# A change to a kernel

A Trainium2 kernel in Tile. Each change is traced through the code before it is run; then its result is given, and at the end why.

## The inputs

From the reference program:

~~~python
D_MODEL = 1024
BATCH = 1
SEQ = 256
DEPTH = 2
N_MIXERS = 2
SSM_EXPAND = 2
D_INNER = SSM_EXPAND * D_MODEL
HEAD_DIM = 64
N_SSM_HEADS = D_INNER // HEAD_DIM
N_GROUPS = 4
HEADS_PER_GROUP = N_SSM_HEADS // N_GROUPS
D_STATE = 128
SSM_CONV = 4
CONV_DIM = D_INNER + 2 * N_GROUPS * D_STATE
IN_PROJ_DIM = 2 * D_INNER + 2 * N_GROUPS * D_STATE + N_SSM_HEADS
CHUNK = 128
CF_KERNEL = 31
N_MEM = 256
XA_HEADS = 4
XA_HEAD_DIM = D_MODEL // XA_HEADS
D_FF = 2816
FFN_CONV = 3
EPS = 1e-6
_first_inputs = first_inputs
_narrow_inputs = first_inputs
PLE_DIM = 256
D_FF_2 = 4 * D_MODEL
NORM_EPS = 1e-6
ROPE_THETA = 500000.0
ROPE_FRACTION = 4
Q_BLOCK = 128
SB_HEADS = 8
SB_HEAD_DIM = 64
DIFF_HEADS = 4
DIFF_HEAD_DIM = 64
DIFF_V_DIM = 2 * DIFF_HEAD_DIM
SB_WIDTH = SB_HEADS * SB_HEAD_DIM
DIFF_QK_WIDTH = DIFF_HEADS * 2 * DIFF_HEAD_DIM
DIFF_V_WIDTH = DIFF_HEADS * DIFF_V_DIM
EVEN_IN_WIDTH = 3 * SB_WIDTH + 2 * DIFF_QK_WIDTH + DIFF_V_WIDTH
MOBA_HEADS = 16
MOBA_BLOCK = 256
def setup_inputs(seed=0):
    out = dict(first_inputs(seed))
    for name, value in second_inputs(seed + 1).items():
        if name != "x":
            out[name + "_2"] = value
    for name, value in third_inputs(seed + 2).items():
        if name != "x":
            out[name + "_3"] = value
    return out
def setup_inputs(seed=0):
    import zlib
    import numpy as np
    out = dict(_drawn_inputs(seed))
    spreads = {}
    factors = {'diff_lam_q1_2': 3.185,
     'diff_lam_k1_2': 2.752,
     'diff_lam_q2_2': 4.681,
     'diff_lam_k2_2': 3.238,
     'ple_norm_2': 2.827,
     'attn_norm_w_3': 4.043,
     'hg_lower_bound_3': 3.491,
     'hg_out_norm_w_3': 5.549,
     'mla_q_norm_w_3': 8.0,
     'mla_kv_norm_w_3': 8.0,
     'ffn_norm_w_3': 3.725,
     'router_group_b_3': 31.192,
     'router_expert_b_3': 8.0,
     'final_norm_w_3': 7.839}
    for name, (base, spread) in spreads.items():
        noise = np.random.default_rng([zlib.crc32(name.encode()), seed]).standard_normal(out[name].shape)
        drawn = base * np.exp(spread * noise) if base else spread * noise
        out[name] = __import__('jax').numpy.asarray(drawn.astype(out[name].dtype))
    for name, factor in factors.items():
        out[name] = (out[name] * factor).astype(out[name].dtype)
    return out
~~~

## The kernel

This version passes the check below. Parts that the changes do not touch are left out, as marked.

~~~python
import math
from contextlib import ExitStack
import numpy as np
import concourse.bass as bass
import concourse.tile as tile
from concourse import mybir
F32 = mybir.dt.float32
F32R = mybir.dt.float32r
BF16 = mybir.dt.bfloat16
I32 = mybir.dt.int32
U8 = mybir.dt.uint8
AF = mybir.ActivationFunctionType
OP = mybir.AluOpType
AX = mybir.AxisListType
PSUM = bass.MemoryType.PSUM
P = 128
T = 256
D = 1024
KD = 8
EPS = 1e-6
NEG = -30000.0
def phase(f):
    def g(self, *a, **kw):
        outer = self.sp
        with self.tc.tile_pool(name=self.nm(f.__name__), bufs=1, reuse_waits="tile") as sp:
            self.sp = sp
            r = f(self, *a, **kw)
        self.sp = outer
        return r
    return g
class Net:
    def __init__(self, tc, ctx, ins):
        self.tc = tc
        self.nc = tc.nc
        self.I = ins
        pool = lambda name, **kw: ctx.enter_context(tc.tile_pool(name=name, bufs=1, **kw))
        self.cp = pool("cp")
        self.pp = pool("pp", space=PSUM)
        self.sp = None
        self.uid = 0
        self.fillers = []
    def dense_pools(self, ctx):
        pool = lambda name: ctx.enter_context(self.tc.tile_pool(name=name, bufs=1))
        self.wp, self.bp, self.gp = pool("wp"), pool("bp"), pool("gp")
    def moe_pools(self, ctx):
        pool = lambda name: ctx.enter_context(self.tc.tile_pool(name=name, bufs=1, reuse_waits="tile"))
        self.ep, self.bp, self.gp = pool("ep"), pool("mb"), pool("mg")
        self.NBIG, self.NW4 = 2, 3
    def nm(self, s):
        self.uid += 1
        return f"{s}_{self.uid}"
    def const(self, shape, dt, name):
        return self.cp.tile(shape, dt, tag=name, name=name)
    def big(self, shape, dt=F32, name="b"):
        return self.bp.tile(shape, dt, tag="b", name=self.nm(name), bufs=self.NBIG)
    def small(self, shape, dt=F32, tag="s", bufs=2):
        return self.sp.tile(shape, dt, tag=tag, name=self.nm(tag), bufs=bufs)
    def w4(self, shape, dt=F32):
        return self.gp.tile(shape, dt, tag="w4", name=self.nm("w4"), bufs=self.NW4)
    def w2(self, shape, dt=F32):
        return self.gp.tile(shape, dt, tag="w2", name=self.nm("w2"), bufs=self.NW2)
    def w1(self, shape, dt=F32):
        return self.gp.tile(shape, dt, tag="w1", name=self.nm("w1"), bufs=self.NW1)
    def tiny(self, n, tag="t", bufs=8):
        return self.gp.tile([P, n], F32, tag=f"{tag}{n}", name=self.nm(tag), bufs=bufs)
    def junk(self, n):
        return self.gp.tile([P, 512], BF16, tag="junk", name=self.nm("junk"), bufs=2)[:, :n]
    def psum(self, name="ps", tag="ps"):
        return self.pp.tile([P, 512], F32, tag=tag, name=self.nm(name), bufs=4)
    NBIG = 9
    NRAW = 3
    NHL = 3
# ... lines 73 to 75 left out
    def setup(self):
        nc = self.nc
        ones = self.ones = self.const([P, P], F32, "ones")
        nc.gpsimd.memset(ones, 1.0)
        def sel(name, dt, base, cm, step, op, fill_in, fill_out):
            t = self.const([P, P], F32, name + "_f")
            nc.gpsimd.memset(t, fill_in)
            nc.gpsimd.affine_select(out=t, in_=t, compare_op=op, fill=fill_out, base=base,
                                    pattern=[[step, P]], channel_multiplier=cm)
            if dt == F32:
                return t
            u = self.const([P, P], dt, name)
            nc.gpsimd.tensor_copy(u, t)
            return u
# ... lines 90 to 112 left out
        base = self.ncols = getattr(self, "ncols", 0)
# ... lines 114 to 133 left out
    def col(self, name, i, n=1):
        t, off = self.cols[name]
        return t[:, off + i:off + i + n]
    def bcast(self, ap, n=D, tag="bc", bufs=2):
        t = self.w4([P, n]) if n == D else self.small([P, n], F32, tag, bufs)
        self.nc.scalar.dma_start(t, ap.partition_broadcast(P))
        return t
    def chunk(self, parts):
        nc = self.nc
        raw = self.wp.tile([P, 2048], F32, tag="raw", name=self.nm("raw"), bufs=self.NRAW)
        hi = self.wp.tile([P, 2048], F32R, tag="hi", name=self.nm("hi"), bufs=self.NHL)
        lo = self.wp.tile([P, 2048], F32R, tag="lo", name=self.nm("lo"), bufs=self.NHL)
# ... lines 146 to 156 left out
    def mm3(self, out, a, b, start, stop):
        nc = self.nc
        nc.tensor.matmul(out, a[0], b[0], start=start, stop=False)
        nc.tensor.matmul(out, a[0], b[1], start=False, stop=False)
        nc.tensor.matmul(out, a[1], b[0], start=False, stop=stop)
    def gemm_b_chunk(self, xT, views, kn, n, by_tile=False, tag="ga"):
        ps = self.psum("gb", tag)
        out = ps.rearrange("p (j t) -> p j t", t=T)
        hi, lo = views
        for c in ((slice(0, P), slice(P, T)) if by_tile else (slice(0, T),)):
            for j in range(n // P):
                for k in range(kn):
                    w = (hi[:, k, j * P:(j + 1) * P], lo[:, k, j * P:(j + 1) * P])
                    self.mm3(out[:, j, c], w, (xT[0][:, k, c], xT[1][:, k, c]), k == 0, k == kn - 1)
        return out
    def col_chunk(self, xT, w, c0, by_tile=False, tag="ga"):
        views, = self.chunk([self.w_cols(w, c0, 256)])
        return self.gemm_b_chunk(xT, views, 8, 256, by_tile, tag)
    def w_cols(self, w, c0, n):
        return w[:, c0:c0 + n].rearrange("(k p) n -> p k n", p=P)
    def w_rows(self, w, k0, kn):
        return w[k0 * P:(k0 + kn) * P, :].rearrange("(k p) n -> p k n", p=P)
    def gemm_a_acc(self, acc, views, xT, xk, kn, first, last, tts=(0, 1)):
        hi, lo = views
        nh = len(acc[0])
        w = hi.shape[2] // nh
        for tt in tts:
            for k in range(kn):
                for h in range(nh):
                    x = tuple(t[:, xk + k, tt * P:(tt + 1) * P] for t in xT)
                    ww = tuple(t[:, k, h * w:(h + 1) * w] for t in (hi, lo))
                    self.mm3(acc[tt][h][:, :w], x, ww, first and k == 0, last and k == kn - 1)
    def gemm_a(self, w, xT, K, after=None):
        acc = [[self.psum("acc", "ga") for _ in range(2)] for _ in range(2)]
        self.gemm_a_rows(acc, w, [(k, xT, k) for k in range(0, K, 2)])
        return acc
# ... lines 193 to 205 left out
    def gemm_a_cols(self, w, xT, K, c0, n, tag="ga"):
        kn = min(K, 2048 // n)
        acc = [[self.psum("ac", tag)] for _ in range(2)]
        for k in range(0, K, kn):
            views, = self.chunk([w[k * P:(k + kn) * P, c0:c0 + n].rearrange("(k p) n -> p k n", p=P)])
            self.gemm_a_acc(acc, views, xT, k, kn, k == 0, k + kn >= K)
        return [a[0] for a in acc]
    def split(self, src, hi, lo, scale=None):
        nc = self.nc
        if scale is None:
            nc.scalar.copy(hi, src)
            nc.vector.tensor_sub(lo, src, hi.bitcast(F32))
        else:
            nc.scalar.activation(hi, src, AF.Copy, scale=scale)
            nc.vector.scalar_tensor_tensor(out=lo, in0=src, scalar=scale, in1=hi.bitcast(F32),
                                           op0=OP.mult, op1=OP.subtract)
    def pair(self, name, kn=KD):
        n = kn // 8
        assert kn == 8
        return (self.big([P, kn, T], F32R, name + "h"), self.big([P, kn, T], F32R, name + "l"))
    def rstd(self, parts, n=1):
        nc = self.nc
        v, r = self.tiny(n, "var"), self.tiny(n, "rstd")
        if len(parts) == 1:
            nc.vector.tensor_scalar_add(v, parts[0], EPS)
        else:
            nc.vector.scalar_tensor_tensor(out=v, in0=parts[0], scalar=EPS, in1=parts[1],
                                           op0=OP.add, op1=OP.add)
        nc.gpsimd.tensor_tensor(out=r, in0=v, in1=self.mhalf[:, :n], op=OP.pow)
        return r
    def normed_tile(self, X, tt, g, out=None):
        nc = self.nc
        parts = []
        for h in range(2):
            c = slice(h * 512, (h + 1) * 512)
            ss = self.tiny(1)
            if h == 0:
                nc.scalar.activation(self.junk(512), X[:, tt, c], AF.Square, scale=1.0 / 32, accum_out=ss)
            else:
                nc.vector.scalar_tensor_tensor(out=self.junk(512), in0=X[:, tt, c], scalar=1.0 / D, in1=X[:, tt, c],
                                               op0=OP.mult, op1=OP.mult, accum_out=ss)
            parts.append(ss)
        r = self.rstd(parts)
        xn = self.w4([P, D]) if out is None else out
        for h in range(2):
            c = slice(h * 512, (h + 1) * 512)
            nc.vector.scalar_tensor_tensor(out=xn[:, c], in0=X[:, tt, c], scalar=r, in1=g[:, c],
                                           op0=OP.mult, op1=OP.mult)
        return xn
    def norm_T(self, X, g_ap, finish=None):
        g = self.bcast(g_ap)
        dst = self.pair("xT")
        for tt in range(2):
            if finish is not None:
                finish(tt)
            self.tile_T(self.normed_tile(X, tt, g), 8, dst, tt)
        return dst
    def tile_T(self, x, kn, dst, tt, k0=0):
        nc = self.nc
        for k in range(0, kn, 4):
            w = min(4, kn - k)
            ps = self.psum("tp").rearrange("p (j t) -> p j t", t=P)
            for j in range(w):
                nc.tensor.transpose(ps[:, j], x[:, (k + j) * P:(k + j + 1) * P], self.ident)
            o = tuple(t[:, k0 + k:k0 + k + w, tt * P:(tt + 1) * P] for t in dst)
            self.split(ps[:, :w], *o)
# ... lines 272 to 286 left out
    def post_norm(self, acc, g_ap, X, pre=None):
# ... lines 288 to 308 left out
    def fill(self, n=99):
        for _ in range(min(n, len(self.fillers))):
            self.fillers.pop(0)()
    def mem_kv(self, i):
        nc = self.nc
        w = self.I["xa_kv_w"][i]
        st = {}
        def start():
            M = self.big([P, 2, D], F32, "mem")
            nc.scalar.dma_start(M, self.I["mem"][0].rearrange("(t p) d -> p t d", p=P))
            st["m"] = self.norm_T(M, self.I["xa_mem_g"][i])
            self.kv[i] = (self.big([P, 8, T], F32, "kT"), self.big([P, 2, D], F32, "v"))
        def keys(c):
            if c == 0:
                start()
            nc.vector.tensor_copy(self.kv[i][0][:, 2 * c:2 * c + 2], self.col_chunk(st["m"], w, c * 256, tag="ps"))
        def values(c):
            ps = self.gemm_a_cols(w, st["m"], 8, D + c * 256, 256, "ps")
            for tt in range(2):
                nc.scalar.copy(self.kv[i][1][:, tt, c * 256:(c + 1) * 256], ps[tt][:, :256])
        self.fillers += [lambda c=c: keys(c) for c in range(4)] + [lambda c=c: values(c) for c in range(4)]
    @phase
    def ssm(self, X):
# ... lines 332 to 370 left out
        def conv(ps, ch, out):
            acc, th = self.w1([P, T]), self.w1([P, T])
            wt = lambda k: hw[:, k * 24 + ch:k * 24 + ch + 1]
            nc.scalar.activation(acc, ps, AF.Identity, bias=hw[:, 96 + ch:97 + ch], scale=wt(3))
            for s in range(1, 4):
                nc.vector.scalar_tensor_tensor(out=acc[:, s:], in0=ps[:, :T - s], scalar=wt(3 - s),
                                               in1=acc[:, s:], op0=OP.mult, op1=OP.add)
            nc.scalar.activation(th, acc, AF.Tanh)
            nc.vector.scalar_tensor_tensor(out=out, in0=th, scalar=1.0, in1=acc, op0=OP.add, op1=OP.mult)
        h8 = lambda a: a.rearrange("p (h d) -> p h d", d=64)
        Y = [self.big([P, 2, D], F32, "Y") for _ in range(2)]
        BC = self.big([P, 8, T], F32, "BC")
# ... lines 383 to 410 left out
        CB = self.w4([P, 2, 4, P])
# ... lines 412 to 418 left out
        for g in range(4):
# ... lines 420 to 425 left out
            for c in range(2):
                py = self.psum("y")
                for q in range(2):
                    pseg = self.psum("seg").rearrange("p (h i) -> p h i", i=P)
                    E = self.w2([P, 4, P])
# ... lines 431 to 459 left out
        acc = [[self.psum("acc", "ga") for _ in range(2)] for _ in range(2)]
        def yT(k):
            t = tuple(self.w2([P, 2, T], F32R) for _ in range(2))
            return self.transposed([Y[k // 8][:, tt, (k % 8) * P:(k % 8 + 2) * P] for tt in range(2)], 2,
                                   lambda j: self.col("ssm_norm_g", k + j), t)
# ... lines 465 to 478 left out
        nm = self.small([P, nh], F32, f"nm{nh}", 4)
# ... lines 480 to 518 left out
        acc = self.gemm_a(I["xa_o_w"][i], oT, 8)
# ... lines 520 to 526 left out
        acc = [[self.psum("acc", "ga") for _ in range(2)] for _ in range(2)]
# ... lines 528 to 549 left out
    def ffn(self, acc, up, w, n):
        ready = {0: up(0)}
        def x(c):
            if c + 1 < n:
                ready[c + 1] = up(c + 1)
            return ready.pop(c)
        self.gemm_a_rows(acc, w, [(2 * c, lambda c=c: x(c), 0) for c in range(n)])
    @phase
    def conformer(self, X, finish):
# ... lines 559 to 562 left out
        U = self.big([P, 8, T], F32, "U")
# ... lines 564 to 573 left out
        NPE = 8
# ... lines 575 to 604 left out
        acc = self.gemm_a(I["cf_pw2_w"][0], sT, 8)
        b = self.bcast(I["cf_pw2_b"][0])
        m = [[self.w2([P, 512]) for _ in range(2)] for _ in range(2)]
        done = self.post_norm(m, I["norm_g"][1, 1], X)
        def last(tt):
            for h in range(2):
                nc.vector.tensor_add(m[tt][h], acc[tt][h], b[:, h * 512:(h + 1) * 512])
            done(tt)
        return last
    def rope_tables(self, pos, inv, nf, tag):
        nc = self.nc
        pi_ = self.const([P, 2], I32, tag + "_pi")
        nc.gpsimd.dma_start(pi_, pos[0].rearrange("(t p) -> p t", p=P))
        pf = self.const([P, 2], F32, tag + "_pf")
        nc.vector.tensor_copy(pf, pi_)
        iv = self.const([P, nf], F32, tag + "_iv")
        nc.gpsimd.dma_start(iv, inv.partition_broadcast(P))
        ang = self.const([P, 2, nf], F32, tag + "_ang")
        for tt in range(2):
            nc.vector.tensor_scalar_mul(ang[:, tt], iv, pf[:, tt:tt + 1])
        c1 = 6.28125
        c2 = float(np.float32(np.round((2 * math.pi - c1) * 2 ** 21) / 2 ** 21))
        c3 = 2 * math.pi - c1 - c2
        magic = 1.5 * 2 ** 23
        out = []
        for nm, sh in (("cos", 0.25), ("sin", 0.0)):
            n = self.const([P, 2, nf], F32, tag + nm + "n")
            r = self.const([P, 2, nf], F32, tag + nm)
            nc.vector.tensor_scalar(out=n, in0=ang, scalar1=1 / (2 * math.pi), scalar2=sh, op0=OP.mult, op1=OP.add)
            nc.vector.tensor_scalar_add(n, n, magic)
            nc.vector.tensor_scalar_add(n, n, -magic)
            src = ang
            for c in (c1, c2, c3):
                nc.vector.scalar_tensor_tensor(out=r, in0=n, scalar=-c, in1=src, op0=OP.mult, op1=OP.add)
                src = r
            if sh:
                nc.vector.tensor_scalar_add(r, r, math.pi / 2)
            nc.vector.tensor_scalar(out=r, in0=r, scalar1=3.1415925, scalar2=-3.1415925, op0=OP.min, op1=OP.max)
            nc.scalar.activation(r, r, AF.Sin)
            out.append(r)
        return out
# ... lines 646 to 660 left out
    def masks2(self):
        nc = self.nc
        def sel(name, dt, base, cm, step, op, fill_in, fill_out):
            t = self.small([P, P], F32, "selt", 1)
            nc.gpsimd.memset(t, fill_in)
            nc.gpsimd.affine_select(out=t, in_=t, compare_op=op, fill=fill_out, base=base,
                                    pattern=[[step, P]], channel_multiplier=cm)
            u = self.const([P, P], dt, name)
            nc.gpsimd.tensor_copy(u, t)
            return u
# ... lines 671 to 676 left out
    def a_cols_to(self, w, xT, K, c0, n, dst):
        for c in range(0, n, 512):
            ps = self.gemm_a_cols(w, xT, K, c0 + c, 512)
            for tt in range(2):
                self.nc.scalar.copy(dst[:, tt, c:c + 512], ps[tt])
    def tok_to_ch(self, x, nb, dst):
        for b in range(0, nb, 2):
            ps = self.psum("tc").rearrange("p (j t) -> p j t", t=T)
            for j in range(2):
                for tt in range(2):
                    self.nc.tensor.transpose(ps[:, j, tt * P:(tt + 1) * P], x[:, tt, (b + j) * P:(b + j + 1) * P],
                                             self.ident)
            self.nc.vector.tensor_copy(dst[:, b:b + 2], ps)
# ... lines 690 to 695 left out
        nm = self.small([P, 2], F32, "cnm", 4)
# ... lines 697 to 705 left out
    def causal_scores(self, terms):
        nc = self.nc
        sc = self.psum("sc")
        n = len(terms)
        for tt, (a, b) in enumerate(((0, 128), (128, 384))):
            for i, (q, k) in enumerate(terms):
                nc.tensor.matmul(sc[:, a:b], q[:, tt * P:(tt + 1) * P], k[:, 0:b - a], start=i == 0, stop=False)
            nc.tensor.matmul(sc[:, b - 128:b], self.identb, self.m_causal, start=False, stop=True)
        return sc
    def probs_T(self, p):
        nc = self.nc
        ps = self.psum("pT")
        for a in range(3):
            nc.tensor.transpose(ps[:, a * P:(a + 1) * P], p[:, a * P:(a + 1) * P], self.ident)
        pT = self.w2([P, 384])
        nc.vector.tensor_copy(pT, ps[:, :384])
        return pT
    def causal_out_T(self, out, v, pT):
        nc = self.nc
        nc.tensor.matmul(out, v[:, 0], pT[:, 0:256], start=True, stop=False, skip_group_check=True)
        nc.tensor.matmul(out[:, 128:256], v[:, 1], pT[:, 256:384], start=False, stop=True, skip_group_check=True)
    @phase
    def even_mixer(self, X, finish):
# ... lines 729 to 751 left out
        V = self.big([P, 2, D], F32, "abv")
# ... lines 753 to 822 left out
        acc = self.gemm_a(I["ab_w_out_2"][0], mT, 8)
        return self.add_acc(X, acc)
    def add_acc(self, X, acc):
        def finish(tt):
            for h in range(2):
                c = slice(h * 512, (h + 1) * 512)
                self.nc.vector.tensor_add(X[:, tt, c], acc[tt][h], X[:, tt, c])
        return finish
    @phase
    def odd_mixer(self, X, finish):
# ... lines 833 to 837 left out
        V = self.big([P, 2, D], F32, "mv")
        oT = self.pair("moT")
        def project(c):
            for dst, c0 in ((qT, 0), (kT, D)):
                t = self.w4([P, 2, 512])
                self.a_cols_to(w, xT, 8, c0 + c * 512, 512, t)
                for tt in range(2):
                    self.rope(t[:, tt].rearrange("p (h d) -> p h d", d=64), 8, 8, cos[:, tt], sin[:, tt])
                self.tok_to_ch(t, 4, dst[:, 4 * c:4 * c + 4])
            self.a_cols_to(w, xT, 8, 2 * D + c * 512, 512, V[:, :, c * 512:(c + 1) * 512])
        def heads(hp):
            o = self.psum("o")
            for e in range(2):
                r0 = e * 64
                sc = self.causal_scores([(qT[r0:r0 + 64, hp], kT[r0:r0 + 64, hp])])
                p, r = self.causal_probs(sc, 0.125)
                for tt, (a, b) in enumerate(((0, 128), (128, 384))):
                    nc.vector.tensor_scalar_mul(p[:, a:b], p[:, a:b], r[:, tt:tt + 1])
                pT = self.probs_T(p)
                c = slice((2 * hp + e) * 64, (2 * hp + e + 1) * 64)
                self.causal_out_T(o[r0:r0 + 64, 0:256], V[:, :, c], pT)
            self.split(o[:, 0:256], oT[0][:, hp], oT[1][:, hp])
# ... lines 860 to 865 left out
        acc = self.gemm_a(I["moba_w_out_2"][0], oT, 8)
# ... lines 867 to 871 left out
        acc = [[self.psum("acc", "ga") for _ in range(2)] for _ in range(2)]
        def up(c):
            ps = self.col_chunk(xT, I["w_ff1_2"][i], c * 256, c == 0, "ps")
            r = self.w2([P, 2, T])
            nc.scalar.activation(r, ps, AF.Relu)
            hid = tuple(self.w2([P, 2, T], F32R) for _ in range(2))
            s = self.w2([P, 2, T])
            nc.vector.tensor_mul(s, r, r)
            self.split(s, *hid)
            return hid
# ... lines 882 to 884 left out
    def ple(self, X, i, finish):
# ... lines 886 to 888 left out
        nc.scalar.dma_start(pt, I["p_2"][i, 0].rearrange("(t p) d -> p t d", p=P))
        pT = tuple(self.w2([P, 2, T], F32R) for _ in range(2))
        self.transposed([pt[:, 0], pt[:, 1]], 2, None, pT)
        acc = [[self.psum("acc", "ga") for _ in range(2)] for _ in range(2)]
# ... lines 893 to 897 left out
        acc = self.gemm_a(I["ple_gate_2"][i], xT, 8)
        def last(tt):
            for h in range(2):
                c = slice(h * 512, (h + 1) * 512)
                g = self.w2([P, 512])
                nc.scalar.activation(g, acc[tt][h], AF.Sigmoid)
                nc.vector.tensor_mul(g, g, pp[:, tt, c])
                nc.vector.tensor_add(X[:, tt, c], X[:, tt, c], g)
        return last
    def final_norm(self, X, g_ap, finish=None):
        nc = self.nc
        g = self.bcast(g_ap)
        def last(tt):
            if finish is not None:
                finish(tt)
            self.normed_tile(X, tt, g, X[:, tt])
        return last
    def hgrn(self, xT, w, beside):
        nc, I = self.nc, self.I
        NH = 8
# ... lines 918 to 929 left out
        V = self.big([P, 2, D], F32, "hv")
# ... lines 931 to 948 left out
        Pm = [[self.w2([P, 4, P]) for _ in range(2)] for _ in range(2)]
        def products(kq_l, kq_r, m, hg, first=False):
            for tt in range(2):
                ps = self.psum("hp").rearrange("p (h t) -> p h t", t=P)
                for h in range(4):
                    nc.tensor.matmul(ps[:, h], kq_l[:, h, tt * P:(tt + 1) * P], kq_r[:, h, tt * P:(tt + 1) * P],
                                     start=True, stop=True)
                mask = self.hgmask[:, m:m + 1].to_broadcast([P, 4, P])
                if first:
                    nc.vector.memset(Pm[hg][tt], 0.0)
                nc.vector.copy_predicated(Pm[hg][tt], mask, ps)
        halves = lambda t, m: t.rearrange("p h (n a r) -> p (h n) a r", a=2, r=m)
        for hg in range(2):
            s = slice(hg * 4, hg * 4 + 4)
# ... lines 963 to 972 left out
            for lv, m in enumerate((32, 16, 8, 4, 2)):
                kq = self.w4([P, 4, T])
                o2, b2 = halves(kq, m), halves(b[:, s], m)
                n = o2.shape[1]
                ref = b2[:, :, 0, m - 1:m].to_broadcast([P, n, m])
                nc.gpsimd.tensor_sub(o2[:, :, 0], ref, b2[:, :, 0])
                nc.vector.tensor_sub(o2[:, :, 1], b2[:, :, 1], ref)
                nc.scalar.activation(kq, kq, AF.Exp)
                nc.gpsimd.tensor_mul(o2[:, :, 0], o2[:, :, 0], halves(k[:, s], m)[:, :, 0])
                nc.vector.tensor_mul(o2[:, :, 1], o2[:, :, 1], halves(q[:, s], m)[:, :, 1])
                products(kq, kq, lv, hg)
        G = beside()
# ... lines 985 to 988 left out
        for hg in range(2):
            s = slice(hg * 4, hg * 4 + 4)
            kd = self.w4([P, 4, T])
            v = lambda t: t.rearrange("p h (c r) -> p (h c) r", r=64)
            bb = v(b[:, s])
            nc.vector.tensor_sub(v(kd), bb[:, :, 63:64].to_broadcast([P, 16, 64]), bb)
# ... lines 995 to 1003 left out
        S = [self.w4([P, D]) for _ in range(3)]
        for c in range(3):
            r0, tt = (c % 2) * 64, c // 2
            for hg in range(2):
# ... lines 1008 to 1012 left out
                if c == 0:
                    nc.scalar.copy(S[0][:, hg * 512:(hg + 1) * 512], ps)
                else:
                    for h in range(4):
                        cc = slice((hg * 4 + h) * P, (hg * 4 + h + 1) * P)
# ... lines 1018 to 1020 left out
        O = kdT
        hv = lambda t: t.rearrange("p (h d) -> p h d", d=P)
        for tt in range(2):
            for hg in range(2):
# ... lines 1025 to 1042 left out
            nc.vector.tensor_mul(O[:, tt], O[:, tt], G[:, tt])
        return self.transposed([O[:, 0], O[:, 1]], 8, lambda k: self.col("hg_out_norm_w_3", 0), self.pair("oaT"))
    hgrn = phase(hgrn)
    @phase
    def mla(self, xT, w):
# ... lines 1048 to 1064 left out
        cT = {}
        for nm, c0, n, g in (("q", 0, 384, "mla_q_norm_w_3"), ("kv", 384, 256, "mla_kv_norm_w_3")):
            for tt in range(2):
                ss = self.tiny(1)
# ... lines 1069 to 1071 left out
                nc.vector.tensor_scalar_mul(v, v, r)
            cT[nm] = tuple((self.w4 if n > 256 else self.w2)([P, n // P, T], F32R) for _ in range(2))
            self.transposed([cc[0][:, c0:c0 + n], cc[1][:, c0:c0 + n]], n // P, lambda k, g=g: self.col(g, k), cT[nm])
        qn, kn, V = (self.big([P, 8, T], F32, n) for n in ("qn", "kn", "mlv"))
        V = V.rearrange("p a t -> p (a t)").rearrange("p (t d) -> p t d", t=2)
        qp = self.w4([P, 2, 512])
        for hp in range(4):
# ... lines 1079 to 1086 left out
            for tt in range(2):
                o = pp[:, tt * P:(tt + 1) * P].rearrange("p (j d) -> p j d", j=2)
                for k in range(3):
                    ww = tuple(t[:, k].rearrange("p (j d) -> p j d", j=2)[:, :, 128:192] for t in (hi, lo))
                    self.mm3(o, tuple(t[:, k, tt * P:(tt + 1) * P] for t in cT["q"]), ww, k == 0, k == 2)
                nc.scalar.copy(qp[:, tt, hp * P:(hp + 1) * P], pp[:, tt * P:(tt + 1) * P])
        for tt in range(2):
# ... lines 1094 to 1096 left out
        for g in range(2):
# ... lines 1098 to 1106 left out
            for tt in range(2):
                pv = self.psum("ukv")
                for k in range(2):
                    ww = tuple(t[:, k].rearrange("p (j d) -> p j d", j=4)[:, :, 128:256] for t in (hi, lo))
                    self.mm3(pv.rearrange("p (j d) -> p j d", j=4),
                             tuple(t[:, k, tt * P:(tt + 1) * P] for t in cT["kv"]), ww, k == 0, k == 1)
                nc.scalar.copy(V[:, tt, g * 512:(g + 1) * 512], pv)
        oT = self.pair("obT")
# ... lines 1115 to 1126 left out
    def masks3(self):
        nc = self.nc
        self.hgmask = self.const([P, 7, P], U8, "hgmask")
        t = self.w4([P, 7, P])
        nc.gpsimd.dma_start(t, self.I["hgmask"].rearrange("l s t -> s l t"))
        nc.gpsimd.tensor_copy(self.hgmask, t)
        self.cmask = self.const([P, T], F32, "cmask")
        nc.gpsimd.memset(self.cmask, 1.0)
        nc.gpsimd.memset(self.cmask.rearrange("p (c r) -> p c r", r=64)[:, :, 0:1], 0.0)
    @phase
    def mix3(self, X, finish):
# ... lines 1138 to 1142 left out
        def beside():
# ... lines 1144 to 1150 left out
            G = self.big([P, 2, D], F32, "G")
# ... lines 1152 to 1164 left out
        acc = self.gemm_a(I["w_out_3"][0], y, 8)
        return self.add_acc(X, acc)
    def first_max(self, e, n, iota, tag):
        nc = self.nc
        sm = lambda k: self.small([P, k], F32, f"fm{tag}{k}", 2)
        m = sm(1)
        nc.vector.reduce_max(m, e, axis=AX.X)
        c = self.small([P, n], F32, f"fc{tag}", 2)
        nc.vector.tensor_scalar(out=c, in0=e, scalar1=m, scalar2=-1000.0, op0=OP.is_ge, op1=OP.mult)
        nc.vector.scalar_tensor_tensor(out=c, in0=c, scalar=1000.0, in1=iota[:, :n], op0=OP.add, op1=OP.add)
        i = self.small([P, 1], F32, f"fi{tag}", 2)
        nc.vector.tensor_reduce(out=i, in_=c, axis=AX.X, op=OP.min)
        oh = self.small([P, n], F32, f"fo{tag}", 2)
        nc.vector.tensor_scalar(out=oh, in0=iota[:, :n], scalar1=i, scalar2=None, op0=OP.is_equal)
        return oh, i, m
    @phase
    def router(self, X):
        nc, I = self.nc, self.I
        iota = self.iota
        g = self.bcast(I["ffn_norm_w_3"][0])
        xn = [self.normed_tile(X, tt, g) for tt in range(2)]
        for tt in range(2):
            self.split(xn[tt], self.ht[0][:, tt], self.ht[1][:, tt])
        hT = tuple(self.ep.tile([P, 2048], F32R, tag="ew", name=self.nm("hT"), bufs=self.NEW)
                   .rearrange("p (k t) -> p k t", k=8) for _ in range(2))
        for tt in range(2):
            self.tile_T(xn[tt], 8, hT, tt)
        rw = self.small([P, 8, 72], F32, "rw", 1)
        nc.scalar.dma_start(rw[:, :, 0:8], self.w_cols(I["router_group_w_3"][0], 0, 8))
        nc.scalar.dma_start(rw[:, :, 8:72], self.w_cols(I["router_expert_w_3"][0], 0, 64))
        rh, rl = (self.small([P, 8, 72], F32R, f"rw{e}", 1) for e in "hl")
        self.split(rw, rh, rl)
        rb = self.small([P, 72], F32, "rb", 1)
        nc.scalar.dma_start(rb[:, 0:8], I["router_group_b_3"][0].partition_broadcast(P))
        nc.scalar.dma_start(rb[:, 8:72], I["router_expert_b_3"][0].partition_broadcast(P))
        A = self.small([P, 2, 64], F32, "A", 1)
        for tt in range(2):
            ps = self.psum("lg")[:, :72]
            for k in range(8):
                self.mm3(ps, tuple(t[:, k, tt * P:(tt + 1) * P] for t in hT), (rh[:, k], rl[:, k]), k == 0, k == 7)
            L = self.small([P, 72], F32, "L", 2)
            nc.vector.tensor_add(L, ps, rb)
            s1 = lambda n: self.small([P, 1], F32, n, 2)
            ohg, gi, gm = self.first_max(L[:, 0:8], 8, iota, "g")
            ngm = s1("ngm")
            nc.vector.tensor_scalar_mul(ngm, gm, -1.0)
# ... lines 1211 to 1218 left out
            nc.vector.reduce_sum(es, pr.rearrange("p g e -> p e g"), axis=AX.X)
            oh1, i1, m1 = self.first_max(es, 8, iota, "a")
            es2 = self.small([P, 8], F32, "es2", 2)
            nc.vector.scalar_tensor_tensor(out=es2, in0=oh1, scalar=-1e30, in1=es, op0=OP.mult, op1=OP.add)
            oh2, i2, m2 = self.first_max(es2, 8, iota, "b")
            nm1 = s1("nm1")
            nc.vector.tensor_scalar_mul(nm1, m1, -1.0)
# ... lines 1226 to 1243 left out
            for j, i in enumerate((i1, i2)):
                e = s1(f"ei{j}")
                nc.vector.scalar_tensor_tensor(out=e, in0=gi, scalar=8.0, in1=i, op0=OP.mult, op1=OP.add)
                w = s1(f"ew{j}")
                nc.vector.tensor_mul(w, pw[j], den)
                o = self.small([P, 64], F32, f"oe{j}", 2)
                nc.vector.tensor_scalar(out=o, in0=iota[:, :64], scalar1=e, scalar2=None, op0=OP.is_equal)
                oe.append((o, w))
            nc.vector.tensor_add(A[:, tt], oe[0][0], oe[1][0])
            nc.vector.tensor_scalar_mul(self.wgt[:, tt], oe[0][0], oe[0][1])
            nc.vector.scalar_tensor_tensor(out=self.wgt[:, tt], in0=oe[1][0], scalar=oe[1][1], in1=self.wgt[:, tt],
                                           op0=OP.mult, op1=OP.add)
        tri_lt = self.small([P, P], F32, "tri_lt", 1)
        nc.vector.tensor_sub(tri_lt, self.tri_le, self.ident)
        ps = self.psum("pos")
        nc.tensor.matmul(ps[:, 0:64], tri_lt, A[:, 0], start=True, stop=True)
        nc.tensor.matmul(ps[:, 64:128], self.ones, A[:, 0], start=True, stop=False)
# ... lines 1261 to 1263 left out
        pv = ps[:, 0:128].rearrange("p (t e) -> p t e", t=2)
        nc.vector.scalar_tensor_tensor(out=self.pos, in0=pv, scalar=1.0, in1=A, op0=OP.add, op1=OP.mult)
        nc.vector.tensor_scalar_add(self.pos, self.pos, -1.0)
        cnt, nb = self.small([P, 64], F32, "cnt", 1), self.small([P, 64], F32, "nb", 1)
        nc.vector.tensor_copy(cnt, ps[:, 128:192])
        nc.vector.tensor_scalar(out=nb, in0=cnt, scalar1=64.5, scalar2=None, op0=OP.is_ge)
        for th in (128.5, 192.5):
            nc.vector.scalar_tensor_tensor(out=nb, in0=cnt, scalar=th, in1=nb, op0=OP.is_ge, op1=OP.add)
        inc = self.small([P, 64], F32, "inc", 1)
        nc.vector.tensor_tensor_scan(out=inc, data0=self.ones[:, :64], data1=nb, initial=0.0, op0=OP.mult, op1=OP.add)
        done = self.small([P, 8, 64], F32, "done", 1)
        nc.vector.tensor_tensor(out=done, in0=inc[:, None, :].to_broadcast([P, 8, 64]),
                                in1=iota[:, :8, None].to_broadcast([P, 8, 64]), op=OP.is_le)
        nc.vector.reduce_sum(self.ovf[:, 0:8], done, axis=AX.X)
        nc.vector.tensor_tensor(out=done, in0=done, in1=nb[:, None, :].to_broadcast([P, 8, 64]), op=OP.mult)
        off = self.ovf[:, 8:16]
        nc.vector.reduce_sum(off, done, axis=AX.X)
        nc.vector.tensor_sub(off, iota[:, :8], off)
        nc.vector.tensor_scalar(out=off, in0=off, scalar1=1.0, scalar2=64.0, op0=OP.add, op1=OP.mult)
        oi = self.small([P, 16], F32, "oi", 1)
        nc.vector.tensor_scalar_min(oi[:, 0:8], self.ovf[:, 0:8], 63.0)
        nc.vector.tensor_copy(oi[:, 8:9], inc[:, 63:64])
        nc.vector.tensor_copy(self.ovi[:, 0:9], oi[:, 0:9])
    def expert_weights(self, pool, e):
        nc, I = self.nc, self.I
        src = []
        for n in ("expert_w1_3", "expert_w3_3"):
            w = I[n][0, e]
            src += [w[c * 512:(c + 1) * 512, :].rearrange("(k p) n -> p k n", p=P) for c in range(2)]
        w = I["expert_w2_3"][0, e]
        src += [w[c * 256:(c + 1) * 256, :].rearrange("(k p) n -> p k n", p=P) for c in range(2)]
        return src
    def ew_tile(self, ap):
        t = self.ep.tile([P, 2048], F32, tag="ew", name=self.nm("ew"), bufs=self.NEW)
        v = t.rearrange("p (k n) -> p k n", k=ap.shape[1])
        self.nc.sync.dma_start(v, ap)
        return v
    NEW = 14
    def expert_block(self, acc, ws, posx, wgtx, base, first, last):
        nc = self.nc
        n = len(ws)
        N = n * 64
        oh = self.small([P, 2, n, 64], F32R, f"oh{n}", 2)
        ow = self.small([P, 2, n, 64], F32, f"ow{n}", 2)
        for tt in range(2):
            nc.vector.tensor_tensor(out=oh[:, tt], in0=posx(tt), in1=base, op=OP.is_equal)
            nc.vector.tensor_tensor(out=ow[:, tt], in0=oh[:, tt].bitcast(F32), in1=wgtx(tt), op=OP.mult)
        fl = lambda t: t.rearrange("p n s -> p (n s)")
        xg = self.small([P, 8, N], F32, f"xg{n}", 2)
        for kk in range(2):
            ps = self.psum("xg").rearrange("p (k s) -> p k s", k=4)
            for k in range(4):
                o = ps[:, k, :N]
                c = slice((kk * 4 + k) * P, (kk * 4 + k + 1) * P)
                for tt in range(2):
                    for e in range(2):
                        nc.tensor.matmul(o, self.ht[e][:, tt, c], fl(oh[:, tt]), start=tt == 0 and e == 0,
                                         stop=tt == 1 and e == 1)
            nc.scalar.copy(xg[:, kk * 4:kk * 4 + 4], ps[:, :, :N])
        pt = self.psum("ow").rearrange("p (t s) -> p t s", t=4)
        for tt in range(2):
            nc.tensor.transpose(pt[:N, tt, :P], fl(ow[:, tt]), self.ident)
        owT = self.small([P, 2, P], F32, f"owT{n}", 2)
        nc.vector.tensor_copy(owT[:N], pt[:N, 0:2])
        H = [self.psum("h1"), self.psum("h3")]
        for m in range(2):
            for c in range(2):
                w = [self.ew_tile(s[2 * m + c]) for s in ws]
                for k in range(4):
                    for e in range(n):
                        nc.tensor.matmul(H[m][e * 64:(e + 1) * 64], xg[:, c * 4 + k, e * 64:(e + 1) * 64], w[e][:, k],
                                         start=c == 0 and k == 0, stop=c == 1 and k == 3, skip_group_check=True)
        hid = self.small([P, 512], F32, "hid", 2)
        nc.scalar.activation(hid[:N], H[0][:N], AF.Silu)
        nc.vector.tensor_mul(hid[:N], H[1][:N], hid[:N])
        pt = self.psum("hT").rearrange("p (f s) -> p f s", f=4)
        for f in range(4):
            nc.tensor.transpose(pt[:, f, :N], hid[:N, f * P:(f + 1) * P], self.ident[:N, :N])
        hT = self.small([P, 4, N], F32, f"hT{n}", 2)
        nc.vector.tensor_copy(hT, pt[:, :, :N])
        Y = [self.psum("y0"), self.psum("y1")]
        for c in range(2):
            w = [self.ew_tile(s[4 + c]) for s in ws]
            for k in range(2):
                for h in range(2):
                    for e in range(n):
                        nc.tensor.matmul(Y[h][e * 64:(e + 1) * 64], hT[:, c * 2 + k, e * 64:(e + 1) * 64],
                                         w[e][:, k, h * 512:(h + 1) * 512],
                                         start=c == 0 and k == 0, stop=c == 1 and k == 1, skip_group_check=True)
        y = self.small([P, D], F32, "y", 2)
        for h in range(2):
            c = slice(h * 512, (h + 1) * 512)
            (nc.scalar.copy if h == 0 else nc.vector.tensor_copy)(y[:N, c], Y[h][:N])
        for tt in range(2):
            for h in range(2):
                nc.tensor.matmul(acc[tt][h], owT[:N, tt], y[:N, h * 512:(h + 1) * 512], start=first, stop=last)
    def moe_setup(self):
        nc = self.nc
        ii = self.const([P, 64], I32, "iotai")
        nc.gpsimd.iota(ii, pattern=[[1, 64]], base=0, channel_multiplier=0)
        self.iota = self.const([P, 64], F32, "iota")
        nc.vector.tensor_copy(self.iota, ii)
        self.pos = self.const([P, 2, 64], F32, "pos")
        self.wgt = self.const([P, 2, 64], F32, "wgt")
        self.ovf = self.const([P, 16], F32, "ovf")
        self.ovi = self.const([P, 16], I32, "ovi")
    @phase
    def moe(self, X):
        nc = self.nc
        acc = [[self.psum("moe", "ga") for _ in range(2)] for _ in range(2)]
        base = self.iota[:, None, :].to_broadcast([P, 2, 64])
        for p in range(32):
            e0 = 2 * p
            view = lambda t: (lambda tt: t[:, tt, e0:e0 + 2, None].to_broadcast([P, 2, 64]))
            self.expert_block(acc, [self.expert_weights(None, e0 + i) for i in range(2)], view(self.pos),
                              view(self.wgt), base, p == 0, p == 31)
        return self.add_acc(X, acc)
    @phase
    def moe_overflow(self, X):
        nc, tc = self.nc, self.tc
        n = nc.values_load(self.ovi[0:1, 8:9], min_val=0, max_val=8)
        with tc.For_i(0, n, 1) as i:
            e = nc.values_load(self.ovi[0:1, bass.ds(i, 1)], engines=[mybir.EngineType.SP], min_val=0, max_val=63)
            col = self.small([P, 2], F32, "ocol", 1)
            nc.vector.tensor_copy(col[:, 0:1], self.ovf[:, bass.ds(i, 1)])
            nc.vector.tensor_copy(col[:, 1:2], self.ovf[:, bass.ds(i + 8, 1)])
            ohe = self.small([P, 64], F32, "ohe", 1)
            nc.vector.tensor_scalar(out=ohe, in0=self.iota, scalar1=col[:, 0:1], scalar2=None, op0=OP.is_equal)
            pe, we = self.small([P, 2], F32, "pe", 1), self.small([P, 2], F32, "we", 1)
            for tt in range(2):
                junk = self.small([P, 64], F32, "ojunk", 1)
                for src, dst in ((self.pos, pe), (self.wgt, we)):
                    nc.vector.scalar_tensor_tensor(out=junk, in0=src[:, tt], scalar=1.0, in1=ohe, op0=OP.mult,
                                                   op1=OP.mult, accum_out=dst[:, tt:tt + 1])
            base = self.small([P, 64], F32, "obase", 1)
            nc.vector.tensor_scalar(out=base, in0=self.iota, scalar1=col[:, 1:2], scalar2=None, op0=OP.add)
            acc = [[self.psum("moe", "ga") for _ in range(2)] for _ in range(2)]
            view = lambda t: (lambda tt: t[:, tt:tt + 1, None].to_broadcast([P, 1, 64]))
            self.expert_block(acc, [self.expert_weights(None, e)], view(pe), view(we), base[:, None, :], True, True)
            finish = self.add_acc(X, acc)
            finish(0)
            finish(1)
    def network(self, out):
        nc, tc = self.nc, self.tc
        X = self.const([P, 2, D], F32, "X")
        nc.sync.dma_start(X, self.I["x"][0].rearrange("(t p) d -> p t d", p=P))
        with ExitStack() as ctx:
            self.dense_pools(ctx)
            self.setup()
            self.load_cols(COLS)
            self.masks2()
            self.rope2 = self.rope_tables(self.I["positions_2"], self.I["inv8"], 8, "r2")
            self.rope3 = self.rope_tables(self.I["positions_3"], self.I["inv32"], 32, "r3")
            self.masks3()
            self.moe_setup()
            self.kv = [None, None]
            self.mem_kv(0)
            f = self.ssm(X)
            f = self.xattn(X, 0, f)
            self.mem_kv(1)
            f = self.conv_ffn(X, 0, f)
            f = self.conformer(X, f)
            f = self.xattn(X, 1, f)
            f = self.conv_ffn(X, 1, f)
            for i in range(2):
                f = (self.odd_mixer if i else self.even_mixer)(X, f)
                f = self.relu2_mlp(X, i, f)
                f = self.ple(X, i, f)
            f = self.final_norm(X, self.I["final_norm_2"], f)
            f = self.mix3(X, f)
            f(0)
            f(1)
        with ExitStack() as ctx:
            self.moe_pools(ctx)
            self.ht = self.pair("ht")
            self.ht = tuple(t.rearrange("p a t -> p (a t)").rearrange("p (t d) -> p t d", t=2) for t in self.ht)
            self.router(X)
            f = self.moe(X)
            f(0)
            f(1)
            self.moe_overflow(X)
            f = self.final_norm(X, self.I["final_norm_w_3"])
            for tt in range(2):
                f(tt)
                nc.sync.dma_start(out[0, tt * P:(tt + 1) * P, :], X[:, tt])
COLS = ["ssm_conv_w", "ssm_conv_b", "ssm_norm_g", "cf_pw1_b", "cf_dw_w", "cf_dw_b", "cf_ln_g", "cf_ln_b",
        "ffn_conv_w", "ffn_conv_b", "diff_subln_2", "hg_lower_bound_3", "hg_out_norm_w_3", "mla_q_norm_w_3", "mla_kv_norm_w_3"]
def shape_constants():
    s, t = np.arange(P)[:, None], np.arange(P)[None, :]
    mask = np.zeros((7, P, P), np.float32)
    for i, m in enumerate((32, 16, 8, 4, 2, 1)):
        mask[i] = (s // (2 * m) == t // (2 * m)) & (s % (2 * m) < m) & (t % (2 * m) >= m)
    mask[6] = s == t
    f = np.float32
    return {
        "inv8": (f(500000.0) ** (-(np.arange(0, 16, 2, dtype=f) / f(16)))).astype(f),
        "inv32": (f(10000.0) ** (-np.arange(32, dtype=f) / f(32))).astype(f),
        "hgmask": mask,
    }
def build(inputs):
    import concourse.bacc as bacc
    nc = bacc.Bacc("TRN2", target_bir_lowering=False, num_devices=1)
    arrays, aps = {}, {}
    for name, a in {**inputs, **shape_constants()}.items():
        a = np.ascontiguousarray(a)
        arrays[f"in_{name}_dram"] = a
        aps[name] = nc.dram_tensor(f"in_{name}_dram", a.shape, mybir.dt.from_np(a.dtype), kind="ExternalInput").ap()
    out = nc.dram_tensor("out_0_dram", (1, T, D), F32, kind="ExternalOutput").ap()
    with tile.TileContext(nc) as tc, ExitStack() as ctx:
        Net(tc, ctx, aps).network(out)
    return nc, arrays
def kernel(**inputs):
    from concourse.bass_utils import run_bass_kernel_spmd
    nc, arrays = build(inputs)
    r = run_bass_kernel_spmd(nc, [arrays], core_ids=[0])
    return r.results[0]["out_0_dram"]
~~~

## The check

Each version is built for the chip and then run in the instruction-level simulator with its race detector on. The run must end, and the outputs must be finite and agree with the reference within bounds. A version can fail by a data race, a semaphore race, a deadlock, NaN or inf, wrong values, a read of memory that it has not written, or a refusal by the build. The simulator fills memory that was never written with NaN and refuses most reads of bytes that still belong to an earlier tile. Tile gives a tile its slot at its first write; tiles of one tag take their slots in the order in which the code first writes them, while other ready work may be reordered; a deadlock over slots is found when the kernel is built.

## Change 1, to the kernel above

~~~diff
--- before.py
+++ after.py
@@ -1284,6 +1284,7 @@
         nc.vector.tensor_scalar_min(oi[:, 0:8], self.ovf[:, 0:8], 63.0)
         nc.vector.tensor_copy(oi[:, 8:9], inc[:, 63:64])
         nc.vector.tensor_copy(self.ovi[:, 0:9], oi[:, 0:9])
+        nc.vector.tensor_copy(self.cnti, cnt)
     def expert_weights(self, pool, e):
         nc, I = self.nc, self.I
         src = []
@@ -1293,15 +1294,19 @@
         w = I["expert_w2_3"][0, e]
         src += [w[c * 256:(c + 1) * 256, :].rearrange("(k p) n -> p k n", p=P) for c in range(2)]
         return src
-    def ew_tile(self, ap):
+    def ew_tile(self, ap, cond=None):
         t = self.ep.tile([P, 2048], F32, tag="ew", name=self.nm("ew"), bufs=self.NEW)
         v = t.rearrange("p (k n) -> p k n", k=ap.shape[1])
-        self.nc.sync.dma_start(v, ap)
+        if cond is None:
+            self.nc.sync.dma_start(v, ap)
+        else:
+            self.nc.sync.dma_start(v, ap, cond=cond, bounds_check="skip_entire_dma")
         return v
     NEW = 14
-    def expert_block(self, acc, ws, posx, wgtx, base, first, last):
+    def expert_block(self, acc, ws, posx, wgtx, base, first, last, conds=None):
         nc = self.nc
         n = len(ws)
+        conds = conds or [None] * n
         N = n * 64
         oh = self.small([P, 2, n, 64], F32R, f"oh{n}", 2)
         ow = self.small([P, 2, n, 64], F32, f"ow{n}", 2)
@@ -1328,7 +1333,7 @@
         H = [self.psum("h1"), self.psum("h3")]
         for m in range(2):
             for c in range(2):
-                w = [self.ew_tile(s[2 * m + c]) for s in ws]
+                w = [self.ew_tile(s[2 * m + c], q) for s, q in zip(ws, conds)]
                 for k in range(4):
                     for e in range(n):
                         nc.tensor.matmul(H[m][e * 64:(e + 1) * 64], xg[:, c * 4 + k, e * 64:(e + 1) * 64], w[e][:, k],
@@ -1343,7 +1348,7 @@
         nc.vector.tensor_copy(hT, pt[:, :, :N])
         Y = [self.psum("y0"), self.psum("y1")]
         for c in range(2):
-            w = [self.ew_tile(s[4 + c]) for s in ws]
+            w = [self.ew_tile(s[4 + c], q) for s, q in zip(ws, conds)]
             for k in range(2):
                 for h in range(2):
                     for e in range(n):
@@ -1359,14 +1364,16 @@
                 nc.tensor.matmul(acc[tt][h], owT[:N, tt], y[:N, h * 512:(h + 1) * 512], start=first, stop=last)
     def moe_setup(self):
         nc = self.nc
-        ii = self.const([P, 64], I32, "iotai")
+        tile_ = lambda shape, dt, name: self.gp.tile(shape, dt, tag=name, name=name, bufs=1)
+        ii = tile_([P, 64], I32, "iotai")
         nc.gpsimd.iota(ii, pattern=[[1, 64]], base=0, channel_multiplier=0)
-        self.iota = self.const([P, 64], F32, "iota")
-        nc.vector.tensor_copy(self.iota, ii)
-        self.pos = self.const([P, 2, 64], F32, "pos")
-        self.wgt = self.const([P, 2, 64], F32, "wgt")
-        self.ovf = self.const([P, 16], F32, "ovf")
-        self.ovi = self.const([P, 16], I32, "ovi")
+        self.iota = tile_([P, 64], F32, "iota")
+        nc.gpsimd.tensor_copy(self.iota, ii)
+        self.pos = tile_([P, 2, 64], F32, "pos")
+        self.wgt = tile_([P, 2, 64], F32, "wgt")
+        self.ovf = tile_([P, 16], F32, "ovf")
+        self.ovi = tile_([P, 16], I32, "ovi")
+        self.cnti = tile_([P, 64], I32, "cnti")
     @phase
     def moe(self, X):
         nc = self.nc
@@ -1375,8 +1382,12 @@
         for p in range(32):
             e0 = 2 * p
             view = lambda t: (lambda tt: t[:, tt, e0:e0 + 2, None].to_broadcast([P, 2, 64]))
+            conds = None
+            if p >= 2:
+                conds = [nc.values_load(self.cnti[0:1, e0 + i:e0 + i + 1], engines=[mybir.EngineType.SP],
+                                        min_val=0, max_val=T) > 0 for i in range(2)]
             self.expert_block(acc, [self.expert_weights(None, e0 + i) for i in range(2)], view(self.pos),
-                              view(self.wgt), base, p == 0, p == 31)
+                              view(self.wgt), base, p == 0, p == 31, conds)
         return self.add_acc(X, acc)
     @phase
     def moe_overflow(self, X):
@@ -1415,7 +1426,6 @@
             self.rope2 = self.rope_tables(self.I["positions_2"], self.I["inv8"], 8, "r2")
             self.rope3 = self.rope_tables(self.I["positions_3"], self.I["inv32"], 32, "r3")
             self.masks3()
-            self.moe_setup()
             self.kv = [None, None]
             self.mem_kv(0)
             f = self.ssm(X)
@@ -1435,6 +1445,7 @@
             f(1)
         with ExitStack() as ctx:
             self.moe_pools(ctx)
+            self.moe_setup()
             self.ht = self.pair("ht")
             self.ht = tuple(t.rearrange("p a t -> p (a t)").rearrange("p (t d) -> p t d", t=2) for t in self.ht)
             self.router(X)
~~~

### Trace

1. The diff, hunk by hunk.
- `router`: adds a VectorE copy of `cnt` (fp32 [128, 64], SBUF) into `self.cnti` (int32).
- `ew_tile`: the SP-queue DMA into a tag "ew" tile (pool "ep", `NEW = 14` slots, [128, 2048] fp32) can carry `cond` and `bounds_check="skip_entire_dma"`.
- `expert_block`: takes `conds`, one per expert.
- w1/w3 loads pass the expert's condition.
- w2 loads pass the same condition.
- `moe_setup`: `iotai`, `iota`, `pos`, `wgt`, `ovf`, `ovi` move from pool "cp" to `self.gp`; `cnti` is new; the `iota` cast moves from VectorE to GpSimd.
- `moe`: for `p >= 2`, two SP `values_load` of `cnti[0, e0 + i]`, compared with `> 0`.
- `network`: `moe_setup()` moves from the dense section to just after `moe_pools(ctx)`.

2. The moved setup. Does a name get used before it exists? After `moe_pools`, `self.gp` is pool "mg", which stays open through `router`, `moe`, `moe_overflow` and the last `final_norm`. The printed readers of `self.iota`, `pos`, `wgt`, `ovf` and `ovi` are those phases only, all called after the new position. Parts of the dense phases and of `router` are left out and are not guessed at. Per partition the moved tiles are 256 + 256 + 512 + 512 + 64 + 64 bytes, plus 256 for `cnti`: 1920 bytes. "cp" shrinks by 1664 of them, so the MoE section grows by about 256 bytes.

3. GpSimd `iota` then GpSimd `tensor_copy(self.iota, ii)`. Both operands are in SBUF, legal for an engine with no PSUM access. The Trainium skill, "GPSIMD Engine Reference", warns that consecutive Pool instructions are no barrier between cores. Here each partition is read by the core that wrote it, and the copy reads tile `ii`, so Tile records the dependency. Values 0 to 63 convert exactly.

4. Who writes `cnti`? `nc.vector.tensor_copy(self.cnti, cnt)` covers all [128, 64], after `nc.vector.tensor_copy(cnt, ps[:, 128:192])`. The matmul into those PSUM columns is among the left-out lines; the thresholds 64.5, 128.5, 192.5 show that `cnt` is tokens per expert. The `values_load` calls come in `moe`, traced after `router`, and read that tile. Indices run from `e0 = 4` (p = 2) to 62 + 1 = 63 (p = 31), inside 64 columns. Each token sets two distinct experts in `A`, so a count is at most 256 = `max_val`.

5. Slot arithmetic for "ew". `router` takes two tiles for `hT` (numbers 0 and 1), written in full by `tile_T`. Each `expert_block` with n = 2 takes 2·2·2 = 8 tiles for w1/w3 and 2·2 = 4 for w2, 12 in all. Block 0 takes tiles 2 to 13 and block 1 tiles 14 to 25, both unconditional. With 14 slots, every slot has been written by tile 13, and tiles 14 and 15 replace the `hT` data under a rotating order. This explains the `p >= 2` guard: from tile 26 on, a slot physically holds finite weights of an earlier tile.

6. A skipped load, by hand. Take p = 2 with `cnti[0, 4] = 0`. Tiles 26, 28, 30, 32, 34, 36 belong to expert 4, and their DMAs are skipped. The readers carry no condition:
`nc.tensor.matmul(H[m][e * 64:(e + 1) * 64], xg[...], w[e][:, k], ...)` for k = 0 to 3, and `w[e][:, k, h * 512:(h + 1) * 512]` for `Y`.
Does anything else write tile 26? `ew_tile` has the one DMA and no memset. So the matmul m = 0, c = 0, k = 0, e = 0 reads 512 columns of a tile to which no byte was written; the bytes are those left by the tile 14 places earlier, tile 12 under a rotating order. The same holds for p = 16 (tiles 194 to 205) and p = 31 (tiles 374 to 385).

7. Would the arithmetic survive? For an empty expert `self.pos` is (pv + 1)·0 − 1 = −1 for every token, which matches no `base` value 0 to 63. So `oh` and `ow` are 0, `xg` is 0, `H` is 0 × finite = 0, `hid` is Silu(0)·0 = 0, `Y` is 0, and `owT` adds 0 to `acc`. The values would be right and no NaN arises, since step 5 leaves no never-written slot. The check, however, refuses most reads of bytes that still belong to an earlier tile, and step 6 is such a read, provided the skipped DMA does not count as the new tile's write. How the simulator books a skipped DMA is not printed, and the Trainium skill does not say; by the printed lines no bytes land.

8. Is any expert among 4 to 63 empty? There are 256 tokens × 2 = 512 assignments over 64 experts, a mean of 8; an even spread would leave an expert empty with probability about e^−8 each. The routing is not even: `router_group_b_3` is scaled by 31.192 and `router_expert_b_3` by 8.0, and `rb` is added to the logits in `L`. Against this, `ffn_norm_w_3` × 3.725 enlarges the token-dependent logits. The base scales are not printed. A disfavoured group empties up to eight experts at once, and the overflow path for counts above 64 points to skew. At least one empty expert among 60 is likely, though not provable from the text.

9. Semaphores of a skipped DMA. The Trainium skill, "DMA: Bandwidth & Descriptors", states that only the full increment of 16 means the data landed. If a skip dropped that increment, TensorE would hang on it. Tile generates these waits and its handling of `cond` is not printed, so no hang follows from the code.

10. The build. `moe` adds 60 `values_load` on SP in an unrolled loop, each value used by six DMAs. Registers are a limited resource, and how many values are live at once depends on the schedule. `cond` together with `bounds_check` on a statically addressed source may also be checked by the builder. Neither refusal can be derived from the printed lines. `moe_overflow` passes no `conds`, so `[None] * 1` keeps its loads unconditional.

11. Weighing. Steps 2 to 4 close. A build refusal (step 10) would come first in time and a hang (step 9) is conceivable, but both rest on unseen behaviour. The fault that the printed lines show is step 6: an unconditional matmul reads an "ew" tile whose only write was skipped, on every schedule, once one expert from 4 to 63 has no token. A pass needs all 60 occupied or the skip booked as a write. The forecast is a refused read of an earlier tile's bytes, at the first `H` matmul of the first empty expert.

Verdict before the run: it reads memory that it has not written, or goes out of bounds (chance of passing: 33 in 100).

### Result

The version read memory that it had not written, or went out of bounds.

~~~text
RuntimeError: Attempt to read data for sbuf tensor ew_2987_19488 (id: 2396) accessed memory that's potentially conflicting with
  - ew_2948_19258 (line 1298, 
~~~

## Trying a fix

Step 6 found this. Suffixes 2987 and 2948 differ by 39: at 27 names per block, that is the "ew" tile 14 places earlier. Line 1298 is the allocation in `ew_tile`; the message is cut after it. Skipped loads must leave readable bytes in a live tile.

~~~diff
--- before.py
+++ after.py
@@ -1296,5 +1296,10 @@
         return src
     def ew_tile(self, ap, cond=None):
-        t = self.ep.tile([P, 2048], F32, tag="ew", name=self.nm("ew"), bufs=self.NEW)
+        if self.ring is None or len(self.ring) < self.NEW:
+            t = self.ep.tile([P, 2048], F32, tag="ew", name=self.nm("ew"), bufs=self.NEW)
+        else:
+            t = self.ring.pop(0)
+        if self.ring is not None:
+            self.ring.append(t)
         v = t.rearrange("p (k n) -> p k n", k=ap.shape[1])
         if cond is None:
@@ -1304,4 +1309,5 @@
         return v
     NEW = 14
+    ring = None
     def expert_block(self, acc, ws, posx, wgtx, base, first, last, conds=None):
         nc = self.nc
@@ -1380,4 +1386,5 @@
         acc = [[self.psum("moe", "ga") for _ in range(2)] for _ in range(2)]
         base = self.iota[:, None, :].to_broadcast([P, 2, 64])
+        self.ring = []
         for p in range(32):
             e0 = 2 * p
@@ -1389,4 +1396,5 @@
             self.expert_block(acc, [self.expert_weights(None, e0 + i) for i in range(2)], view(self.pos),
                               view(self.wgt), base, p == 0, p == 31, conds)
+        self.ring = None
         return self.add_acc(X, acc)
     @phase
~~~

`moe` now rotates 14 live tiles. The 24 unconditional loads of blocks 0 and 1 fill them all, so a skipped DMA leaves finite weights of the same tile, which `xg` = 0 cancels. Slots and space stay 14. `moe_overflow` takes new tiles after the ring's last readers. The remaining risks are the ordering that the race detector sees around a skipped DMA, and a later fault that the first one hid. Chance of passing: 77 in 100.

The patched version passed the check.

The pass confirms that `cond` loads build and run, and that their readers are accepted once all 14 ring tiles were written unconditionally; the patched version was not run on a chip. The patch mostly quiets the check: an empty expert still skips its loads and its matmuls still read stale weights, but those now belong to its own tile. It gives up a free choice of slot in `moe`, where each load waits for the readers 14 loads back. `w2` loads share `ew_tile`, so nothing else needs mending.

## Why change 1 failed

The deciding rule is the check's: most reads of bytes that still belong to an earlier tile are refused, and these matmuls' reads of `w` are among them. Before the change, the unconditional DMA in `ew_tile` wrote every fresh tile before its matmuls.

Under the rotating slot order of step 5 the checker alone objects: an empty expert has `oh`, `xg` and `owT` at zero, and finite stale weights times zero add nothing to `acc` (on a chip: not run). The ring makes that finiteness follow from the code instead of from the slot order.

On a chip. This change was not run on one.

The trace in hindsight. Step 6 decided it, and holds. Steps 5 and 6 assumed a rotating slot order, step 4 rested on left-out lines for `cnt`, and step 8 on an estimate. The runs settle the doubts for this check: the build accepts `cond` and the 60 loads (step 10), some expert from 4 to 63 is empty (step 8), the simulator does not book a skip as a write (step 7), and it does not hang on one (step 9); the patched version keeps the same conditional DMAs.

To carry over. When a load into a freshly allocated pool tile becomes conditional, check whether its readers carry the same condition; if not, for most reads the bytes they read on the skipped path must have been written earlier under that same tile's name, and the result must not depend on their stale values.
